# A change to a kernel

A Trainium2 kernel in raw Bass. Each change is traced through the code before it is run; then its result is given, and at the end why.

## The inputs

From the reference program:

~~~python
D_MODEL = 1024
BATCH = 1
SEQ = 256
DEPTH = 2
CHUNK = 64
N_A = DEPTH // 2
N_B = DEPTH - N_A
N_DENSE = (DEPTH + 1) // 2
N_MOE = DEPTH // 2
RET_HEADS = 8
RET_DK = D_MODEL // RET_HEADS
RET_DV = 2 * D_MODEL // RET_HEADS
RET_IN = 2 * RET_HEADS * RET_DK + 2 * RET_HEADS * RET_DV
ROPE_BASE = 10000.0
SB_HEADS = 16
SB_DH = D_MODEL // SB_HEADS
Q_BLOCK = 128
FF_DENSE = 2816
N_EXPERTS = 8
TOP_K = 2
FF_EXPERT = 3584
EPS = 1e-6
kernel_name = "yoco_retention_stickbreaking_moe_adaln"
_drawn_inputs = setup_inputs
def setup_inputs(seed: int = 0) -> dict:
    key = jax.random.key(seed)
    ks = jax.random.split(key, 24)
    D = D_MODEL
    def nrm(k, shape, fan_in, s=1.0):
        return jax.random.normal(k, shape, jnp.float32) * (s * fan_in ** -0.5)
    def gain(k, shape):
        return 1.0 + 0.02 * jax.random.normal(k, shape, jnp.float32)
    x = jax.random.normal(ks[0], (BATCH, SEQ, D), jnp.float32)
    c = jax.random.normal(ks[1], (BATCH, D), jnp.float32)
    offset = jax.random.randint(ks[2], (BATCH, 1), 0, 4096, dtype=jnp.int32)
    positions = offset + jnp.arange(SEQ, dtype=jnp.int32)[None, :]
    return {
        "x": x,
        "c": c,
        "positions": positions,
        "ada_w": nrm(ks[3], (DEPTH, D, 6 * D), D, 0.5),
        "ada_b": 0.02 * jax.random.normal(ks[4], (DEPTH, 6 * D), jnp.float32),
        "norm_mix": gain(ks[5], (DEPTH, D)),
        "norm_ff": gain(ks[6], (DEPTH, D)),
        "ret_w_in": nrm(ks[7], (N_A, D, RET_IN), D),
        "ret_gn": gain(ks[8], (N_A, RET_HEADS * RET_DV)),
        "ret_w_out": nrm(ks[9], (N_A, RET_HEADS * RET_DV, D), RET_HEADS * RET_DV),
        "kv_ada_w": nrm(ks[10], (D, 2 * D), D, 0.5),
        "kv_ada_b": 0.02 * jax.random.normal(ks[11], (2 * D,), jnp.float32),
        "kv_norm": gain(ks[12], (D,)),
        "kv_w": nrm(ks[13], (D, 2 * SB_HEADS * SB_DH), D),
        "sb_w_q": nrm(ks[14], (N_B, D, SB_HEADS * SB_DH), D),
        "sb_w_out": nrm(ks[15], (N_B, SB_HEADS * SB_DH, D), SB_HEADS * SB_DH),
        "ff_w_in": nrm(ks[16], (N_DENSE, D, 2 * FF_DENSE), D),
        "ff_w_out": nrm(ks[17], (N_DENSE, FF_DENSE, D), FF_DENSE),
        "moe_router": nrm(ks[18], (N_MOE, D, N_EXPERTS), D),
        "moe_w_in": nrm(ks[19], (N_MOE, N_EXPERTS, D, 2 * FF_EXPERT), D),
        "moe_w_out": nrm(ks[20], (N_MOE, N_EXPERTS, FF_EXPERT, D), FF_EXPERT),
        "final_norm": gain(ks[21], (D,)),
    }
def setup_inputs(seed=0):
    import zlib
    import numpy as np
    out = dict(_drawn_inputs(seed))
    spreads = {}
    factors = {'norm_mix': 5.543,
     'norm_ff': 4.844,
     'ret_gn': 8.0,
     'kv_ada_b': 6.269,
     'kv_norm': 25.569,
     'final_norm': 7.467}
    for name, (base, spread) in spreads.items():
        noise = np.random.default_rng([zlib.crc32(name.encode()), seed]).standard_normal(out[name].shape)
        drawn = base * np.exp(spread * noise) if base else spread * noise
        out[name] = __import__('jax').numpy.asarray(drawn.astype(out[name].dtype))
    for name, factor in factors.items():
        out[name] = (out[name] * factor).astype(out[name].dtype)
    return out
~~~

## The kernel

This version passes the check below. Parts that the changes do not touch are left out, as marked.

~~~python
from contextlib import ExitStack
import numpy as np
import concourse.bass as bass
from concourse import mybir
P = 128
S = 256
D = 1024
NB = S // P
KC = D // P
TW = 512
RET_HEADS, DK, DV, CHUNK = 8, 128, 256, 64
PAIRS = RET_HEADS // 2
SB_HEADS, DH = 16, 64
FF = 2816
# ... lines 15 to 20 stand in the diff
DMA_SCRATCH = 2048
PAIR_STEPS = 5
HALF = 2048
U_RET = 0
U_OUT = U_RET + 6 * PAIRS
U_FF = U_OUT + 8
U_KV = U_FF + 3 * FT
# ... lines 28 to 34 left out
def trunk(nc, x_d, c_d, pos_d, ada_w, ada_b, norm_mix, norm_ff, ret_w_in, ret_gn, ret_w_out, kv_ada_w,
# ... lines 36 to 39 left out
    ds = bass.ds
    ctx = ExitStack()
    with ctx:
# ... lines 43 to 47 left out
        w_hi = sb("w_hi", [P, RING, HALF], f32r)
        w_lo = sb("w_lo", [P, RING, HALF], f32r)
        x = sb("x", [P, NB, D])
# ... lines 51 to 53 left out
        acc = sb("acc", [P, 2, TW])
        gate_m = sb("gate_m", [P, D])
        gate_f = sb("gate_f", [P, D])
        RA = sb("RA", [P, 8192], f32r)
        FA = sb("FA", [P, 9216])
        ident = sb("ident", [P, P])
        ones = sb("ones", [P, P])
        before = sb("before", [P, P])
        after = sb("after", [P, P])
        slot_no = sb("slot_no", [P, P])
# ... lines 64 to 69 left out
        stat = sb("stat", [P, 64])
# ... lines 71 to 74 left out
        npass_t = sb("npass_t", [P, 1], i32)
        pos_i = sb("pos_i", [P, NB], i32)
        ps = ctx.enter_context(nc.psum_tensor("ps", [P, 8, 512], f32))
        def fa(off, *shape):
            n = int(np.prod(shape))
            v = FA[:, off:off + n]
            if len(shape) == 1:
                return v
            names = "abcd"[:len(shape)]
            return v.rearrange(f"p ({' '.join(names)}) -> p {' '.join(names)}", **dict(zip(names, shape)))
        def ra(off, *shape):
            n = int(np.prod(shape))
            v = RA[:, off:off + n]
            if len(shape) == 1:
                return v
            names = "abcd"[:len(shape)]
            return v.rearrange(f"p ({' '.join(names)}) -> p {' '.join(names)}", **dict(zip(names, shape)))
        qk = fa(0, NB, 512)
        qkr = fa(1024, NB, 512)
        v_t = fa(2048, NB, 512)
        gs = fa(3072, NB, 512)
        r32 = fa(4096, 4, S)
        qkT = fa(5120, 4, S)
        PT = fa(6144, 2, 384)
        decay = fa(6912, 2, 384)
        rope_t = fa(7680, 2, 512)
        rT_hi = ra(0, 16, S)
        rT_lo = ra(4096, 16, S)
        ada_first = raw[:, 4:6, :]
        diag0, diag1 = fa(1024, KC, P), fa(0, KC, P)
        xn = fa(6144, NB, D)
        xn0 = fa(2048, NB, D)
        h32 = fa(6144, KC, S)
        h32_0 = fa(2048, KC, S)
        def h32_at(q):
            return h32_0 if q == 0 else h32
        f_sa = fa(0, NB, FW)
        f_g = fa(512, NB, FW)
        f_tmp = fa(1024, NB, D)
        fT_hi = ra(0, 2, S)
        fT_lo = ra(512, 2, S)
        v_all = fa(0, NB, D)
        qT = fa(2048, KC, S)
        kT = fa(4096, KC, S)
        qk_t = (fa(8192, NB, 512), fa(6144, NB, 512))
        hq_hi = ra(0, KC, S)
        hq_lo = ra(2048, KC, S)
        ada_flat = ada[:, :, :].rearrange("p a b -> p (a b)")
        diag2 = diag3 = ada_flat[:, 3072:4096].rearrange("p (c q) -> p c q", c=KC)
        oT_hi = ra(0, KC, S)
        oT_lo = ra(2048, KC, S)
        def at_buf(c, n):
            src = (FA[:, 6144:9216] if c % 2 == 0 else ada_flat[:, 0:3072])
            off = (c // 2 % 2) * 1536 + n * 768
# ... lines 129 to 148 stand in the diff
        ang, red, kk, tmp_r = (fa(64 + 128 * n, NB, 64) for n in range(4))
        k_int = fa(64 + 128 * 4, NB, 64).bitcast(i32)
        rows = fa(1024, 2, P)
        fnorm = fa(4096, D)
        small_in = sem("small_in"); pos_in = sem("pos_in"); x_in = sem("x_in"); rw_in = sem("rw_in")
        fnorm_in = sem("fnorm_in"); ang_ok = sem("ang_ok"); rs_ok = sem("rs_ok")
        const_ok = sem("const_ok"); pchain = sem("pchain")
        vecT_done = sem("vecT_done"); vec_ok = sem("vec_ok"); cond_ok = sem("cond_ok")
        w_in = [sem(f"w_in{n}") for n in range(RAW)]
        hi_done = sem("hi_done"); lo_done = sem("lo_done"); w_used = sem("w_used")
# ... lines 159 to 179 left out
        sel_ok = sem("sel_ok"); cnt_done = sem("cnt_done"); npass_ok = sem("npass_ok")
        hk_done = sem("hk_done"); hk_hi_ok = sem("hk_hi_ok"); hk_ok = sem("hk_ok"); yg_ok = sem("yg_ok")
        hot_ok = sem("hot_ok"); ga_done = sem("ga_done"); hgh_ok = sem("hgh_ok"); hgl_ok = sem("hgl_ok")
        hgT_done = sem("hgT_done"); ht_ok = sem("ht_ok"); yacc_ok = sem("yacc_ok")
        hotT_done = sem("hotT_done"); hotT_ok = sem("hotT_ok")
        esa_ok = sem("esa_ok"); eg_ok = sem("eg_ok"); eT_done = sem("eT_done")
        eTh_ok = sem("eTh_ok"); eTl_ok = sem("eTl_ok"); yh_ok = sem("yh_ok")
# ... lines 187 to 192 left out
        def _(sp):
            def free(c, m=0):
                if c >= RAW:
                    sp.wait_ge(lo_done, before_half(c - RAW + 1, m))
            def cols_of(w, row, col, n):
                return w[ds(row, 4 * P), ds(col, n)].rearrange("(t p) n -> p t n", p=P)
# ... lines 199 to 203 left out
            def load_half(c, m, w, row, col):
                free(c, m)
                sp.dma_start(slot4(c, 0, TW), cols_of(w, row, col, TW)).then_inc(w_in[c % RAW], 32)
            def load_half2(c, m, w, row, col_a, col_b):
                free(c, m)
                for n, col in enumerate((col_a, col_b)):
                    sp.dma_start(slot4(c, n * FW, FW), cols_of(w, row, col, FW)).then_inc(w_in[c % RAW], 16)
            def load_rows(c, m, w, row):
                free(c, m)
                sp.dma_start(raw[:, c % RAW, :].rearrange("p (t n) -> p t n", t=2),
                             w[ds(row, 2 * P), :].rearrange("(t p) n -> p t n", p=P)).then_inc(w_in[c % RAW], 32)
            def load_ada(u, h, k=0):
                t = u if u < 3 else u + 1
                w, t0 = (ada_w[0], 0) if t < 12 else (kv_ada_w, 12) if t < 16 else (ada_w[1], 16)
                if u > 0:
                    sp.wait_ge(ada_step, 8 * (u - 1) + 4 * (h + 1) + 16 * k)
                sp.dma_start(ada[:, h, :].rearrange("p (t n) -> p t n", t=4),
                             cols_of(w, h * 4 * P, k * 2 * TW + (t - t0) * TW, TW)).then_inc(ada_in[h], 16)
            for row, src in ((0, ada_b[0]), (48, kv_ada_b), (64, ada_b[1])):
                n = src.shape[0] // P
                sp.dma_start(rows[row:row + n, 0, :], src.rearrange("(r c) -> r c", c=P)).then_inc(small_in, 16)
            load_ada(0, 0)
            load_ada(0, 1)
            sp.dma_start(x[:, :, :], x_d[0].rearrange("(b p) d -> p b d", p=P)).then_inc(x_in, 16)
            with nc.allow_non_contiguous_dma(reason="256 positions, one per partition"):
                sp.dma_start(pos_i[:, :], pos_d[0].rearrange("(b p) -> p b", p=P)).then_inc(pos_in, 16)
            sp.dma_start(freq, freq_d.to_broadcast([P, DK // 2])).then_inc(pos_in, 16)
            w_r = ret_w_in[0]
            K0, V0, G0 = RET_HEADS * DK, 2 * RET_HEADS * DK, 2 * RET_HEADS * DK + RET_HEADS * DV
            def load_decay(i):
                sp.dma_start(decay, decay_d[ds(i * P, P), :].rearrange("p (h t) -> p h t", h=2)).then_inc(decay_in, 16)
            for h in range(2):
                sp.dma_start(ada_first[:, h, :].rearrange("p (t n) -> p t n", t=4),
                             cols_of(ada_w[0], h * 4 * P, 3 * TW, TW)).then_inc(first_in, 16)
# ... lines 238 to 244 left out
            sp.wait_ge(first_done, 1)
            load_tile(4, 0, w_r, 0, G0)
            with sp.Fori(0, PAIRS - 1) as k:
# ... lines 248 to 252 left out
                sp.wait_ge(ada_step, 26 + 16 * k)
# ... lines 254 to 259 left out
            for m in range(8):
                load_rows(U_OUT + m, 0, ret_w_out[0], m * 2 * P)
                if m == 2:
                    sp.wait_ge(pt_ok, PAIRS - 1)
# ... lines 264 to 290 left out
            with sp.Fori(0, 3) as k:
# ... lines 292 to 303 left out
            halves = [(kv_w, h, col) for col in (D, D + TW, 0, TW) for h in range(2)]
            halves += [(w, h, t * TW) for w in (sb_w_q[0], sb_w_out[0]) for t in range(2) for h in range(2)]
# ... lines 306 to 314 left out
            def experts(m_pass):
                def load_ab(c, m, e, col):
                    for ab in range(2):
                        load_tile(c + 2 * ab, m, w_ab, e * D, col + ab * FE)
                def load_out(c, m, e, row):
                    for h in range(2):
                        load_rows(c + h, m, w_dn, e * FE + (row + h * 2 * P))
                def later_tiles(e, m):
                    with sp.Fori(0, ET - 1) as k:
                        load_ab(U_MOE + 4, m + k, e, k * TW + TW)
                        load_out(U_MOE + 8, m + k, e, k * TW)
                load_ab(U_MOE, m_pass, 0, 0)
                with sp.Fori(0, NE - 1) as e:
                    m = ET * e + m_pass
                    later_tiles(e, m)
                    load_ab(U_MOE + MOE_U - 2, m, e + 1, 0)
                    load_out(U_MOE + MOE_U + 2, m, e, (ET - 1) * TW)
                m = m_pass + ET * (NE - 1)
                later_tiles(NE - 1, m)
# ... lines 334 to 342 stand in the diff
                sp.dma_start(out_d[0, b * P:(b + 1) * P, :], x[:, b, :]).then_inc(stored, 16)
            sp.wait_ge(stored, NB * 16)
        @block.gpsimd
        def _(pool):
            steps = Chain(pool, pchain)
            steps.link(pool.memset(ones[:, :], 1.0))
            pool.memset(eps[:, :], EPS)
            steps.link(pool.iota(slot_no[:, :], pattern=[[1, P]], base=0, channel_multiplier=0,
                                 allow_small_or_imprecise_dtypes=True))
            pool.affine_select(out=ident[:, :], in_=ones[:, :], compare_op=ALU.is_equal, fill=0.0, base=0,
                               pattern=[[-1, P]], channel_multiplier=1)
            pool.affine_select(out=before[:, :], in_=ones[:, :], compare_op=ALU.is_gt, fill=0.0, base=0,
                               pattern=[[1, P]], channel_multiplier=-1)
            pool.affine_select(out=after[:, :], in_=ones[:, :], compare_op=ALU.is_gt, fill=0.0, base=0,
                               pattern=[[-1, P]], channel_multiplier=1)
            pool.affine_select(out=causal[:, :], in_=ones[:, :], compare_op=ALU.is_gt, fill=0.0, base=0,
                               pattern=[[1, P]], channel_multiplier=-1).then_inc(const_ok, 1)
            def diagonal(g, dg, col, tiles):
                pool.wait_ge(mod_ok, tiles)
                pool.tensor_tensor(dg, ident[:, :].unsqueeze(1).to_broadcast([P, KC, P]),
                                   modc[:, col:col + KC].unsqueeze(2).to_broadcast([P, KC, P]),
                                   ALU.mult).then_inc(diag_ok, 1)
            def rope(i):
# ... lines 366 to 371 left out
                pool.tensor_tensor(ta, t1, cs, ALU.mult)
                steps.link(pool.tensor_tensor(tb, t2, sn, ALU.mult))
                if not isinstance(i, int):
                    pool.wait_ge(qkT_done, i)
                steps.link(pool.tensor_tensor(o1, ta, tb, ALU.subtract))
                pool.tensor_tensor(ta, t1, sn, ALU.mult)
                steps.link(pool.tensor_tensor(tb, t2, cs, ALU.mult))
                pool.tensor_tensor(o2, ta, tb, ALU.add).then_inc(roped, 1)
            pool.wait_ge(rt_ok, 2)
            rope(0)
            with pool.Fori(0, PAIRS - 1) as k:
# ... lines 383 to 391 left out
            for c in range(KC):
                pool.wait_ge(a0_ok, c + 1)
                a = on_diagonal(at_buf(c, 0))
                pool.tensor_tensor(a, a, mask, ALU.mult).then_inc(am_ok, 1)
# ... lines 396 to 398 left out
        def _(pe):
            def passes(out, a_hi, a_lo, b_hi, b_lo, first, last):
                pe.matmul(out, a_hi, b_hi, start=first, stop=False)
                pe.matmul(out, a_hi, b_lo, start=False, stop=False)
                return pe.matmul(out, a_lo, b_hi, start=False, stop=last)
            def landed(c, m, q):
                pe.wait_ge(lo_done, before_half(c, m) + (q + 1))
            def by_rows(c, m, a_hi, a_lo, kc0, blocks, bank0, first, last_one):
                s = c % RING
                for t in range(2):
                    landed(c, m, t)
                    for b in range(blocks):
                        tok = slice(b * P, (b + 1) * P)
                        for n in range(2):
                            cols = slice(t * D + n * TW, t * D + (n + 1) * TW)
                            last = passes(ps[:, bank0 + 2 * b + n, :], a_hi[:, kc0 + t, tok], a_lo[:, kc0 + t, tok],
                                          w_hi[:, s, cols], w_lo[:, s, cols], first and t == 0, last_one and t == 1)
                    last.then_inc(w_used, 1)
# ... lines 417 to 438 left out
            pe.transpose(ps[:, 4, P:P + 48], rows[0:48, 1, :], ident[0:48, 0:48]).then_inc(vecT_done, 1)
# ... lines 440 to 443 left out
            for c in range(4):
                for kc in range(KC):
                    cols = slice(kc % 4 * TW + c * P, kc % 4 * TW + (c + 1) * P)
# ... lines 447 to 459 left out
            def tile(c, m, banks, q=None, a_hi=hT_hi, a_lo=hT_lo):
                for h in range(2):
                    s = (c + h) % RING
                    for t in range(4):
# ... lines 464 to 467 left out
                        kc = 4 * h + t
                        cols = slice(t * TW, (t + 1) * TW)
# ... lines 470 to 473 left out
                        if t % 2:
                            last.then_inc(w_used, 1)
# ... lines 476 to 583 left out
            def transpose_kq(n):
                pe.wait_ge(kv_ev, n + 3)
                bank = 2 * (n % 2)
# ... lines 587 to 633 left out
            def mix_values(c):
# ... lines 635 to 638 left out
                for h in range(2):
                    o = ps[DH * h:DH * (h + 1), 6 + c % 2, :]
                    vc = slice((2 * c + h) * DH, (2 * c + h + 1) * DH)
# ... lines 642 to 662 left out
            for t in range(2):
                for h in range(2):
                    c = U_SBO + 2 * t + h
                    for q in range(4):
                        if q % 2 == 0:
                            landed(c, 0, q // 2)
                        kc, cols = 4 * h + q, slice(q * TW, (q + 1) * TW)
                        for b in range(NB):
                            tok = slice(b * P, (b + 1) * P)
                            last = passes(ps[:, 2 * b + t, :], oT_hi[:, kc, tok], oT_lo[:, kc, tok],
                                          w_hi[:, c % RING, cols], w_lo[:, c % RING, cols], kc == 0, kc == KC - 1)
                        if q % 2:
                            last.then_inc(w_used, 1)
# ... lines 676 to 680 left out
            for b in range(NB):
                for c in range(KC):
                    last = pe.transpose(ps[:, 2 * b + c // 4, (c % 4) * P:(c % 4 + 1) * P],
                                        h32[:, c, b * P:(b + 1) * P], ident[:, :])
            last.then_inc(hk_done, 1)
            pe.wait_ge(rw_in, 16)
            for b in range(NB):
                for kc in range(KC):
                    last = pe.matmul(ps[:, 4, b * NE:(b + 1) * NE], h32[:, kc, b * P:(b + 1) * P], rw[:, kc, :],
                                     start=kc == 0, stop=kc == KC - 1)
            last.then_inc(rt_done, 1)
            pe.wait_ge(sel_ok, 1)
            pe.matmul(ps[:, 5, 0:8], before[:, :], sel[:, 0, :], start=True, stop=True)
            pe.matmul(ps[:, 5, 8:16], ones[:, :], sel[:, 0, :], start=True, stop=False)
            pe.matmul(ps[:, 5, 8:16], before[:, :], sel[:, 1, :], start=False, stop=True)
            pe.matmul(ps[:, 5, 16:24], ones[:, :], sel[:, 0, :], start=True, stop=False)
            pe.matmul(ps[:, 5, 16:24], ones[:, :], sel[:, 1, :], start=False, stop=True).then_inc(cnt_done, 1)
            def up(c, m, bank):
                for h in range(2):
                    s = (c + h) % RING
                    for t in range(4):
# ... lines 702 to 738 stand in the diff
                pe.wait_ge(hotT_ok, ne + 1)
                for b in range(NB):
                    for n in range(2):
                        o, cols = ps[:, 6 - 2 * b + n, :], slice(n * TW, (n + 1) * TW)
                        pe.matmul(o, hotT[:, b * P:(b + 1) * P], y_hi[:, cols], start=True, stop=False)
                        last = pe.matmul(o, hotT[:, b * P:(b + 1) * P], y_lo[:, cols], start=False, stop=True)
                    last.then_inc(scat_done, 1)
            def step(j, me, ne, more=True):
                c, n = U_MOE + 4 + RAW * (j - 1), me + j
                pe.wait_ge(eg_ok, n)
# ... lines 749 to 755 left out
                    transpose_gathered(ne + 1)
                if j == ET + 1:
                    pe.wait_ge(yacc_ok, NB * (ne + 1))
                down(c + 4, me, n - 1, j == 1 or j == ET + 1, j == ET)
                if j == ET - 2 and more:
                    gather(ne + 1)
                transpose_product(n)
# ... lines 763 to 769 stand in the diff
                    gather(NE * p)
                transpose_gathered(NE * p)
                pe.wait_ge(hgl_ok, NE * p + 1)
                up(U_MOE, m0, 0)
                up(U_MOE + 2, m0, 1)
                transpose_product(m0)
                step(1, m0, NE * p)
                with pe.Fori(0, NE - 1) as e:
                    ne = NE * p + e
# ... lines 779 to 783 left out
                ne = NE * p + (NE - 1)
# ... lines 785 to 790 left out
        def _(act):
            steps = Chain(act, achain)
            def split_quarters(c, m, first, end):
                for n in range(first, end):
                    cn, cols = c + n // 2, slice(n % 2 * HALF // 2, (n % 2 + 1) * HALF // 2)
                    if n == first or n % 2 == 0:
                        act.wait_ge(w_in[cn % RAW], 32 * (cn // RAW + 1) + 32 * m)
                    if cn >= RING:
                        act.wait_ge(w_used, before_half(cn - RING, m) + (n % 2 + 1))
                    act.activation(w_hi[:, cn % RING, cols], raw[:, cn % RAW, cols], ACT.Copy).then_inc(hi_done, 1)
            def split(c, m=0):
                split_quarters(c, m, 0, 2)
            def root_mean_square(n):
                act.activation(stat[:, 18:19], eps[:, :], ACT.Sqrt)
                for b in range(NB):
                    if 0 < n < 4:
                        act.wait_ge(x_ok, NB * (n - 1) + b + 1)
                    if n == 4 and b == 0:
                        act.wait_ge(yacc_ok, NB * NE * npass)
                    act.activation((xn0 if n == 0 else xn)[:, b, :], x[:, b, :], ACT.Square,
                                   accum_out=stat[:, b:b + 1]).then_inc(ss_ok, 1)
                act.wait_ge(ss_ok, NB * (n + 1))
                act.activation(stat[:, 4:6], stat[:, 0:2], ACT.Sqrt, bias=eps[:, :], scale=1.0 / D).then_inc(rs_ok, 1)
            def head_roots(i):
                act.wait_ge(var_ok, i + 1)
                act.activation(stat[:, 24:28], mv[:, :, 1], ACT.Sqrt, bias=eps[:, :]).then_inc(sd_ok, 1)
            def modulate(q, n, shift, hT_free, dst=hT_hi):
                def bank(i):
# ... lines 819 to 823 left out
                    for c in (2 * i, 2 * i + 1):
                        ins = act.activation(h32_at(q)[:, c, :], ps[:, i, (c % 2) * S:(c % 2 + 1) * S], ACT.Identity,
                                             bias=modc[:, shift + c:shift + c + 1], scale=scol[:, q, c:c + 1])
                    ins.then_inc(h32a_ok, 1)
                def high(i):
                    act.wait_ge(h32b_ok if i % 2 else h32a_ok, 2 * q + i // 2 + 1)
                    if hT_free and i == 0:
                        act.wait_ge(w_used, before_half(hT_free))
                    act.activation(dst[:, 2 * i:2 * i + 2, :], h32_at(q)[:, 2 * i:2 * i + 2, :], ACT.Copy)\
# ... lines 833 to 841 left out
            def gate_out(g, tile, bank):
                act.wait_ge(gbc_done, g + 1)
                act.activation(tile[:, :].rearrange("p (n q) -> p n q", n=2), ps[:, bank:bank + 2, :],
                               ACT.Copy).then_inc(gbc_ev, 1)
# ... lines 846 to 852 left out
            act.activation(cond[:, :], vec[:, V_C:V_C + KC], ACT.Silu).then_inc(cond_ok, 1)
# ... lines 854 to 862 left out
            def high_r(i):
                act.wait_ge(r32_ok, i + 1)
                act.activation(rT_hi[:, ds(i * 4, 4), :], r32, ACT.Copy).then_inc(rTh_ok, 1)
            def pair_of_heads(i, m):
# ... lines 867 to 872 left out
                act.wait_ge(w_used, before_half(2, m))
                act.activation(qk, ps[:, 0:2, :], ACT.Copy).then_inc(qk_ev, 1)
# ... lines 875 to 880 left out
                act.wait_ge(w_used, before_half(4, m))
                act.activation(v_t, ps[:, 2:4, :], ACT.Copy).then_inc(v_ev, 1)
# ... lines 883 to 893 left out
                act.wait_ge(w_used, before_half(6, m))
                act.activation(gs, ps[:, 2:4, :], ACT.Silu).then_inc(gs_ok, 1)
# ... lines 896 to 913 left out
            def ff_act(j, c, m):
                act.wait_ge(w_used, before_half(c, m))
                if not (isinstance(j, int) and j == 0):
                    act.wait_ge(fg_ok, j)
                act.activation(f_sa, ps[:, 0:2, 0:FW], ACT.Silu).then_inc(fsa_ok, 1)
            def ff_high(j):
                act.wait_ge(fT_done, j + 1)
                act.activation(fT_hi.rearrange("p c s -> p (c s)"), ps[:, 2, :], ACT.Copy).then_inc(fTh_ok, 1)
# ... lines 922 to 936 left out
            def tile_out(n, dst):
                act.wait_ge(w_used, before_half(U_KV + 2 * n + 2))
                bank = 4 + 2 * (n % 2)
                act.activation(dst, ps[:, bank:bank + 2, :], ACT.Copy).then_inc(kv_ev, 1)
            def kq_out(n):
                act.wait_ge(kqT_done, n + 1)
                bank = 2 * (n % 2)
# ... lines 944 to 947 left out
            tile_out(0, v_all[:, :, 0:TW])
            split_quarters(U_KV, 0, 9, 13)
            tile_out(1, v_all[:, :, TW:D])
# ... lines 951 to 965 left out
            def decline(c):
# ... lines 967 to 972 left out
                steps.link(act.activation(b0, ps[:, 2 * (c % 3):2 * (c % 3) + 2, 0:384], ACT.Abs))
# ... lines 974 to 980 left out
            def high_o(c):
                act.wait_ge(av_done, c + 1)
                act.activation(oT_hi[:, c, :], ps[:, 6 + c % 2, 0:S], ACT.Copy).then_inc(oh_ok, 1)
# ... lines 984 to 1000 left out
            gate_out(3, gate_f, 6)
            root_mean_square(3)
            split(U_MOE)
            modulate(4, 3, FF1 + SH, 0, None)
            split(U_MOE + 1)
            act.wait_ge(hk_done, 1)
            act.activation(hk_hi.rearrange("p b (n q) -> p (b n) q", n=2), ps[:, 0:4, :], ACT.Copy)\
               .then_inc(hk_hi_ok, 1)
            split(U_MOE + 2)
            act.wait_ge(dm_ok, 1)
# ... lines 1011 to 1026 stand in the diff
                act.activation(y_hi, y32, ACT.Copy).then_inc(yh_ok, 1)
            def step(j, me, ne, more=True):
                c, n = U_MOE + 4 + RAW * (j - 1), me + j
                split_quarters(c, me, 5, 9)
                act.wait_ge(eg_ok, n)
                tile_silu(n, c + 2, me)
                split_quarters(c, me, 9, 12)
                if j < ET - 1 or more:
                    split_quarters(c, me, 12, 14)
                    if j == ET - 1:
                        gathered_high(ne + 1)
                    split_quarters(c, me, 14, 17)
                tile_high(n)
                if j == ET:
# ... lines 1041 to 1051 stand in the diff
                    for h in range(3):
                        split(U_MOE + h, m0)
                gathered_out(NE * p)
                gathered_high(NE * p)
                split(U_MOE + 3, m0)
                tile_silu(m0, U_MOE + 2, m0)
                split_quarters(U_MOE + 4, m0, 0, 5)
                tile_high(m0)
                step(1, m0, NE * p)
                with act.Fori(0, NE - 1) as e:
                    ne = NE * p + e
# ... lines 1063 to 1065 left out
                ne = NE * p + (NE - 1)
# ... lines 1067 to 1074 left out
        def _(dve):
            steps = Chain(dve, vchain)
            v = nc.vector
            def split_quarters(c, m, first, end):
                for n in range(first, end):
                    cn, cols = c + n // 2, slice(n % 2 * HALF // 2, (n % 2 + 1) * HALF // 2)
                    dve.wait_ge(hi_done, before_half(cn, m) + (n % 2 + 1))
                    v.tensor_tensor(w_lo[:, cn % RING, cols], raw[:, cn % RAW, cols],
                                    w_hi[:, cn % RING, cols].bitcast(f32), ALU.subtract).then_inc(lo_done, 1)
            def split(c, m=0):
                split_quarters(c, m, 0, 2)
            def ada_steps(u, first, end, k=0):
                a, k8 = acc[:, u % 2, :], 16 * k
                for kc in range(first, end):
                    h, cols = kc // 4, slice(kc % 4 * TW, (kc % 4 + 1) * TW)
                    if kc == 0 and u >= 2:
                        dve.wait_ge(acc_red, u - 1 + 2 * k)
                    if kc % 4 == 0:
                        dve.wait_ge(ada_in[h], 16 * (u + 1) + 32 * k)
                    if kc == 0:
                        ins = v.tensor_scalar(a, ada[:, h, cols], cond[:, 0:1], None, ALU.mult)
                    else:
                        dve.wait_ge(ada_step, 8 * u + kc + k8)
                        ins = v.scalar_tensor_tensor(a, ada[:, h, cols], cond[:, kc:kc + 1], a, ALU.mult, ALU.add)
                    ins.then_inc(ada_step, 1)
# ... lines 1100 to 1107 left out
            def mod_out(u, bank, k=0):
# ... lines 1109 to 1112 left out
                steps.link(v.tensor_reduce(tsum[:, :], ps[:, bank, :].rearrange("p (c q) -> p c q", c=4), AX.X, ALU.add))
                col = slice(4 * t, 4 * t + 4) if isinstance(k, int) and k == 0 else ds(8 * k + 4 * t, 4)
                v.tensor_tensor(modc[:, col], tsum[:, :], vec[:, col], ALU.add).then_inc(mod_ok, 1)
            def scale_col(q, at_scale, gain, tiles):
                dve.wait_ge(mod_ok, tiles)
                v.scalar_tensor_tensor(scol[:, q, :], modc[:, at_scale:at_scale + KC], 1.0, vec[:, gain:gain + KC],
                                       ALU.add, ALU.mult).then_inc(scol_ok, 1)
            def normed(n):
                dve.wait_ge(rs_ok, n + 1)
                steps.link(v.reciprocal(stat[:, 6:8], stat[:, 4:6]))
                for b in range(NB):
                    v.tensor_scalar((xn0 if n == 0 else xn)[:, b, :], x[:, b, :], stat[:, 6 + b:7 + b], None,
                                    ALU.mult).then_inc(xn_ok, 1)
            def modulate(q, n, shift, dst=hT_lo, hi=hT_hi):
                def bank(i):
# ... lines 1128 to 1132 left out
                    for c in (2 * i, 2 * i + 1):
                        ins = v.tensor_scalar(h32_at(q)[:, c, :], ps[:, i, (c % 2) * S:(c % 2 + 1) * S],
                                              scol[:, q, c:c + 1], modc[:, shift + c:shift + c + 1], ALU.mult, ALU.add)
                    ins.then_inc(h32b_ok, 1)
# ... lines 1137 to 1148 left out
            def add_gated(bank, gate, tmp):
                for b in range(NB):
# ... lines 1151 to 1153 left out
                    v.tensor_tensor(x[:, b, :], x[:, b, :], tmp[:, b, :], ALU.add).then_inc(x_ok, 1)
# ... lines 1155 to 1160 left out
            for b in range(NB):
                ins = v.tensor_scalar(ang[:, b, :], freq, stat[:, 8 + b:9 + b], None, ALU.mult)
# ... lines 1163 to 1175 left out
            v.tensor_scalar(tmp_r, tmp_r, -1.0, float(np.pi / 2), ALU.mult, ALU.add).then_inc(ang_ok, 1)
# ... lines 1177 to 1182 left out
            v.tensor_tensor(modc[:, 12:16], ps[:, 5, 0:4], vec[:, 12:16], ALU.add).then_inc(first_ok, 1)
# ... lines 1184 to 1190 left out
            def low_r(i):
                dve.wait_ge(outT_done, i + 1)
                for c in range(4):
                    col = V_GN + 4 * i + c
                    sc_ap = vec[:, col:col + 1] if isinstance(i, int) else vec[:, ds(4 * i + (V_GN + c), 1)]
                    ins = v.tensor_scalar(r32[:, c, :], ps[:, 6 + c // 2, (c % 2) * S:(c % 2 + 1) * S], sc_ap, None,
                                          ALU.mult)
                ins.then_inc(r32_ok, 1)
# ... lines 1199 to 1201 left out
            def decayed(i):
                dve.wait_ge(sc_done, i + 1)
                dve.wait_ge(decay_in, 16 * i + 16)
                v.tensor_tensor(PT, ps[:, 6:8, 0:384], decay, ALU.mult).then_inc(pt_ok, 1)
            def group_norm(i):
                dve.wait_ge(pv_done, i + 1)
                for b in range(NB):
                    for hd in range(2):
                        n = 2 * b + hd
                        ins = v.bn_stats(stat[:, 40 + 6 * n:46 + 6 * n],
# ... lines 1212 to 1214 left out
                for n in range(4):
                    ins = v.bn_aggr(mv[:, n, :], stat[:, 40 + 6 * n:46 + 6 * n])
                ins.then_inc(var_ok, 1)
                dve.wait_ge(var_ok, i + 1)
                dve.wait_ge(gs_ok, i + 1)
                for n in range(4):
                    b, hd = n // 2, n % 2
                    cols = slice(hd * DV, (hd + 1) * DV)
                    ins = v.scalar_tensor_tensor(gs[:, b, cols], ps[:, 4 + b, cols], mv[:, n, 0:1], gs[:, b, cols],
# ... lines 1224 to 1227 left out
                for n in range(4):
                    b, hd = n // 2, n % 2
                    cols = slice(hd * DV, (hd + 1) * DV)
                    ins = v.tensor_scalar(gs[:, b, cols], gs[:, b, cols], stat[:, 28 + n:29 + n], None, ALU.mult)
                ins.then_inc(r_ok, 1)
# ... lines 1233 to 1267 left out
            dve.wait_ge(w_used, before_half(U_FF))
# ... lines 1269 to 1275 left out
            def ff_product(j):
# ... lines 1277 to 1279 left out
                v.tensor_tensor(f_g, ps[:, 0:2, FW:2 * FW], f_sa, ALU.mult).then_inc(fg_ok, 1)
# ... lines 1281 to 1305 left out
            dve.wait_ge(w_used, before_half(U_KV))
# ... lines 1307 to 1319 left out
            def softplus(c):
# ... lines 1321 to 1323 left out
                steps.link(v.scalar_tensor_tensor(b1, z, 0.0, b0, ALU.max, ALU.add))
                v.tensor_tensor(b0, z, b1, ALU.subtract).then_inc(z_used, 1)
                dve.wait_ge(z_used, c + 1)
                v.tensor_tensor(on_diagonal(b1), on_diagonal(b1), mask, ALU.mult).then_inc(lm_ok, 1)
# ... lines 1328 to 1348 left out
            dve.wait_ge(w_used, before_half(U_MOE))
# ... lines 1350 to 1357 left out
            v.tensor_tensor(hk_lo.rearrange("p b (n q) -> p (b n) q", n=2), ps[:, 0:4, :],
                            hk_hi.rearrange("p b (n q) -> p (b n) q", n=2).bitcast(f32), ALU.subtract).then_inc(hk_ok, 1)
            dve.wait_ge(rt_done, 1)
            steps.link(v.tensor_copy(logit, ps[:, 4, 0:2 * NE].rearrange("p (b e) -> p b e", b=NB)))
            for b in range(NB):
                ins = v.max(mx[:, b, :], logit[:, b, :])
            steps.link(ins)
            v.tensor_tensor(stat[:, 32:34], mx[:, :, 1], mx[:, :, 0], ALU.subtract).then_inc(dm_ok, 1)
            for b in range(NB):
                ins = v.max_index(ridx[:, b, :], mx[:, b, :], logit[:, b, :])
            steps.link(ins)
            steps.link(v.tensor_copy(stat[:, 36:40].rearrange("p (b k) -> p b k", b=NB), ridx[:, :, 0:2]))
            for b in range(NB):
                for k2, oh in enumerate((oh1, oh2)):
                    ins = v.tensor_scalar(oh[:, b, :], slot_no[:, 0:NE], stat[:, 36 + 2 * b + k2:37 + 2 * b + k2], None,
                                          ALU.is_equal)
            steps.link(ins)
            v.tensor_tensor(sel, oh1, oh2, ALU.add).then_inc(sel_ok, 1)
            dve.wait_ge(ex_ok, 1)
            steps.link(v.tensor_scalar(stat[:, 10:12], stat[:, 34:36], 1.0, None, ALU.add))
            steps.link(v.reciprocal(stat[:, 12:14], stat[:, 10:12]))
            steps.link(v.tensor_tensor(stat[:, 14:16], stat[:, 12:14], stat[:, 34:36], ALU.mult))
            for b in range(NB):
                ins = v.tensor_scalar(gate_e[:, b, :], oh1[:, b, :], stat[:, 12 + b:13 + b], None, ALU.mult)
            steps.link(ins)
            for b in range(NB):
                ins = v.scalar_tensor_tensor(gate_e[:, b, :], oh2[:, b, :], stat[:, 14 + b:15 + b], gate_e[:, b, :],
                                             ALU.mult, ALU.add)
            steps.link(ins)
# ... lines 1387 to 1417 stand in the diff
            def accumulate(ne, e):
                for b in range(NB):
                    dve.wait_ge(scat_done, NB * ne + b + 1)
                    xb = x[:, b, :].rearrange("p (n q) -> p n q", n=2)
                    v.scalar_tensor_tensor(xb, ps[:, 6 - 2 * b:8 - 2 * b, :], gate_e[:, b, ds(e, 1)], xb,
                                           ALU.mult, ALU.add).then_inc(yacc_ok, 1)
            def step(j, me, ne, e, more=True):
# ... lines 1425 to 1437 left out
                    split_quarters(c, me, 14, 17)
                if j == ET:
                    y_gated(ne, c + 6, me)
                tile_low(n)
                if j == ET:
                    y_low(ne)
                if j == ET - 3 and more:
# ... lines 1445 to 1451 stand in the diff
                m0 = NE * ET * p
                with dve.If(p):
                    for h in range(3):
                        split(U_MOE + h, m0)
                    one_hot(NE * p, 0)
                gathered_low(NE * p)
                split(U_MOE + 3, m0)
# ... lines 1459 to 1462 left out
                step(1, m0, NE * p, 0)
                with dve.Fori(0, NE - 1) as e:
                    ne = NE * p + e
                    me = ET * ne
                    for j in range(2, ET + 2):
                        step(j, me, ne, e)
                ne = NE * p + (NE - 1)
                me = ET * ne
                for j in range(2, ET):
                    step(j, me, ne, NE - 1, more=False)
                split(U_MOE + MOE_U - 2, me)
                split(U_MOE + MOE_U - 1, me)
# ... lines 1475 to 1481 stand in the diff
            steps.link(v.reciprocal(stat[:, 6:8], stat[:, 4:6]))
            for b in range(NB):
                v.scalar_tensor_tensor(x[:, b, :], x[:, b, :], stat[:, 6 + b:7 + b], fnorm, ALU.mult,
                                       ALU.mult).then_inc(o_ok, 1)
class Chain:
    def __init__(self, engine, semaphore):
        self.engine, self.semaphore, self.n, self.base, self.kept = engine, semaphore, 0, 0, []
    def link(self, instruction):
        self.n += 1
        instruction.then_inc(self.semaphore, 1)
        self.engine.wait_ge(self.semaphore, self.base + self.n)
# ... lines 1493 to 1510 left out
def kernel(**inputs):
# ... lines 1512 to 1521 left out
    out = nc.dram_tensor("out_x", (1, S, D), mybir.dt.float32, kind="ExternalOutput").ap()
# ... lines 1523 to 1525 left out
~~~

## The check

Each version is built for the chip and then run in the instruction-level simulator with its race detector on. The run must end, and the outputs must be finite and agree with the reference within bounds. A version can fail by a data race, a semaphore race, a deadlock, NaN or inf, wrong values, a read of memory that it has not written, or a refusal by the build. The simulator fills memory that was never written with NaN and refuses most reads of bytes that still belong to an earlier tile.

## Change 1, to the kernel above

~~~diff
--- before.py
+++ after.py
@@ -15,6 +15,7 @@
 FW = 256
 FT = FF // FW
 NE, FE = 8, 3584
+CAP, SWEEPS = 96, 3
 ET = FE // TW
 EPS = 1e-6
 RAW, RING = 6, 3
@@ -129,20 +130,20 @@
             return src[:, off:off + 768].rearrange("p (h t) -> p h t", h=2)
         def on_diagonal(buf):
             return buf.rearrange("p h (t q) -> p h t q", q=P)[:, :, 0:3:2, :]
-        y32 = fa(0, D)
-        e_sa = fa(2048, TW)
-        e_g = fa(2560, TW)
-        ht = fa(5120, D)
+        y32 = fa(0, D)[0:CAP]
+        e_sa = fa(2048, TW)[0:CAP]
+        e_g = fa(2560, TW)[0:CAP]
+        ht = fa(5120, D)[0:CAP]
         hk_hi = hT_hi[:, :, :].rearrange("p c s -> p (c s)").rearrange("p (b d) -> p b d", b=NB)
         hk_lo = hT_lo[:, :, :].rearrange("p c s -> p (c s)").rearrange("p (b d) -> p b d", b=NB)
-        hg_hi = ra(0, KC, P)
-        hg_lo = ra(1024, KC, P)
-        eT_hi = ra(2048, 4, P)
-        eT_lo = ra(2560, 4, P)
-        hot = ra(3072, NB, P)
-        hotT = ra(3328, S)
-        y_hi = ra(3584, D)
-        y_lo = ra(4608, D)
+        hg_hi = ra(0, KC, CAP)
+        hg_lo = ra(1024, KC, CAP)
+        eT_hi = ra(2048, 4, CAP)
+        eT_lo = ra(2560, 4, CAP)
+        hot = ra(3072, NB, CAP)
+        hotT = ra(3328, S)[0:CAP]
+        y_hi = ra(3584, D)[0:CAP]
+        y_lo = ra(4608, D)[0:CAP]
         logit, gate_e, sel, slot, oh1, oh2, mx = (fa(3072 + 16 * n, NB, NE) for n in range(7))
         rw = fa(3328, KC, NE)
         freq = FA[:, 0:64]
@@ -334,9 +335,9 @@
                 load_out(U_MOE + MOE_U - 2, m, NE - 1, (ET - 1) * TW)
             experts(0)
             sp.wait_ge(npass_ok, 1)
-            npass = sp.value_load(npass_t[0:1, 0:1], min_val=1, max_val=2)
-            with sp.If(npass - 1):
-                experts(NE * ET)
+            npass = sp.value_load(npass_t[0:1, 0:1], min_val=1, max_val=SWEEPS)
+            with sp.Fori(1, npass) as p:
+                experts(NE * ET * p)
             sp.dma_start(fnorm, final_norm.rearrange("(a d) -> a d", a=1).to_broadcast([P, D])).then_inc(fnorm_in, 16)
             for b in range(NB):
                 sp.wait_ge(o_ok, b + 1)
@@ -702,37 +703,46 @@
                         if t % 2 == 0:
                             landed(c + h, m, t // 2)
                         kc, cols = 4 * h + t, slice(t * TW, (t + 1) * TW)
-                        last = passes(ps[:, bank, :], hg_hi[:, kc, :], hg_lo[:, kc, :], w_hi[:, s, cols],
+                        last = passes(ps[0:CAP, bank, :], hg_hi[:, kc, :], hg_lo[:, kc, :], w_hi[:, s, cols],
                                       w_lo[:, s, cols], kc == 0, kc == KC - 1)
                         if t % 2:
                             last.then_inc(w_used, 1)
             def down(c, m, n, first, last_one):
                 pe.wait_ge(eTl_ok, n + 1)
                 for h in range(2):
-                    by_rows(c + h, m, eT_hi, eT_lo, 2 * h, 1, 4, first and h == 0, last_one and h == 1)
+                    s = (c + h) % RING
+                    for t in range(2):
+                        landed(c + h, m, t)
+                        for k in range(2):
+                            cols = slice(t * D + k * TW, t * D + (k + 1) * TW)
+                            last = passes(ps[0:CAP, 4 + k, :], eT_hi[:, 2 * h + t, :], eT_lo[:, 2 * h + t, :],
+                                          w_hi[:, s, cols], w_lo[:, s, cols], first and h == 0 and t == 0,
+                                          last_one and h == 1 and t == 1)
+                        last.then_inc(w_used, 1)
             def transpose_product(n):
                 pe.wait_ge(eg_ok, n + 1)
                 for c in range(4):
-                    last = pe.transpose(ps[:, 2, c * P:(c + 1) * P], e_g[:, c * P:(c + 1) * P], ident[:, :])
+                    last = pe.transpose(ps[:, 2, c * CAP:(c + 1) * CAP], e_g[:, c * P:(c + 1) * P],
+                                        ident[0:CAP, 0:CAP])
                 last.then_inc(eT_done, 1)
             def gather(ne):
                 pe.wait_ge(hot_ok, ne + 1)
                 for n in range(2):
                     cols = slice(n * TW, (n + 1) * TW)
                     for b in range(NB):
-                        pe.matmul(ps[:, 6 + n, :], hot[:, b, :], hk_hi[:, b, cols], start=b == 0, stop=False)
-                        last = pe.matmul(ps[:, 6 + n, :], hot[:, b, :], hk_lo[:, b, cols], start=False,
+                        pe.matmul(ps[0:CAP, 6 + n, :], hot[:, b, :], hk_hi[:, b, cols], start=b == 0, stop=False)
+                        last = pe.matmul(ps[0:CAP, 6 + n, :], hot[:, b, :], hk_lo[:, b, cols], start=False,
                                          stop=b == NB - 1)
                 last.then_inc(ga_done, 1)
             def transpose_gathered(ne):
                 pe.wait_ge(ht_ok, ne + 1)
                 for c in range(KC):
-                    last = pe.transpose(ps[:, 6 + c // 4, (c % 4) * P:(c % 4 + 1) * P], ht[:, c * P:(c + 1) * P],
-                                        ident[:, :])
+                    last = pe.transpose(ps[:, 6 + c // 4, (c % 4) * CAP:(c % 4 + 1) * CAP], ht[:, c * P:(c + 1) * P],
+                                        ident[0:CAP, 0:CAP])
                 last.then_inc(hgT_done, 1)
             def transpose_hot():
                 for b in range(NB):
-                    last = pe.transpose(ps[:, 3, b * P:(b + 1) * P], hot[:, b, :].bitcast(f32), ident[:, :])
+                    last = pe.transpose(ps[0:CAP, 3, b * P:(b + 1) * P], hot[:, b, :].bitcast(f32), ident[:, :])
                 last.then_inc(hotT_done, 1)
             def scatter(ne):
                 pe.wait_ge(yl_ok, ne + 1)
@@ -763,7 +773,7 @@
             pe.wait_ge(hk_ok, 1)
             gather(0)
             pe.wait_ge(npass_ok, 1)
-            npass = pe.value_load(npass_t[0:1, 0:1], min_val=1, max_val=2)
+            npass = pe.value_load(npass_t[0:1, 0:1], min_val=1, max_val=SWEEPS)
             with pe.Fori(0, npass) as p:
                 m0 = NE * ET * p
                 with pe.If(p):
@@ -1011,16 +1021,16 @@
             act.activation(stat[:, 34:36], stat[:, 32:34], ACT.Exp).then_inc(ex_ok, 1)
             def tile_silu(n, c, m):
                 act.wait_ge(w_used, before_half(c, m))
-                act.activation(e_sa, ps[:, 0, :], ACT.Silu).then_inc(esa_ok, 1)
+                act.activation(e_sa, ps[0:CAP, 0, :], ACT.Silu).then_inc(esa_ok, 1)
             def tile_high(n):
                 act.wait_ge(eT_done, n + 1)
-                act.activation(eT_hi.rearrange("p c s -> p (c s)"), ps[:, 2, :], ACT.Copy).then_inc(eTh_ok, 1)
+                act.activation(eT_hi.rearrange("p c s -> p (c s)"), ps[:, 2, 0:4 * CAP], ACT.Copy).then_inc(eTh_ok, 1)
             def gathered_out(ne):
                 act.wait_ge(ga_done, ne + 1)
-                act.activation(ht.rearrange("p (n q) -> p n q", n=2), ps[:, 6:8, :], ACT.Copy).then_inc(ht_ok, 1)
+                act.activation(ht.rearrange("p (n q) -> p n q", n=2), ps[0:CAP, 6:8, :], ACT.Copy).then_inc(ht_ok, 1)
             def gathered_high(ne):
                 act.wait_ge(hgT_done, ne + 1)
-                act.activation(hg_hi.rearrange("p (n c) s -> p n (c s)", n=2), ps[:, 6:8, :], ACT.Copy)\
+                act.activation(hg_hi.rearrange("p (n c) s -> p n (c s)", n=2), ps[:, 6:8, 0:4 * CAP], ACT.Copy)\
                    .then_inc(hgh_ok, 1)
             def y_high(ne):
                 act.wait_ge(yg_ok, ne + 1)
@@ -1041,11 +1051,11 @@
                     y_high(ne)
                 if j == 2:
                     act.wait_ge(hotT_done, ne + 1)
-                    act.activation(hotT, ps[:, 3, 0:S], ACT.Copy).then_inc(hotT_ok, 1)
+                    act.activation(hotT, ps[0:CAP, 3, 0:S], ACT.Copy).then_inc(hotT_ok, 1)
                 if j == ET - 2 and more:
                     gathered_out(ne + 1)
             act.wait_ge(npass_ok, 1)
-            npass = act.value_load(npass_t[0:1, 0:1], min_val=1, max_val=2)
+            npass = act.value_load(npass_t[0:1, 0:1], min_val=1, max_val=SWEEPS)
             with act.Fori(0, npass) as p:
                 m0 = NE * ET * p
                 with act.If(p):
@@ -1387,31 +1397,33 @@
             dve.wait_ge(cnt_done, 1)
             def one_hot(ne, e):
                 for b in range(NB):
-                    ins = v.tensor_scalar(hot[:, b, :], slot_no[:, :], slot[:, b, ds(e, 1)], sel[:, b, ds(e, 1)],
+                    ins = v.tensor_scalar(hot[:, b, :], slot_no[:, 0:CAP], slot[:, b, ds(e, 1)], sel[:, b, ds(e, 1)],
                                           ALU.is_equal, ALU.mult)
                 ins.then_inc(hot_ok, 1)
             steps.link(v.tensor_copy(slot, ps[:, 5, 0:2 * NE].rearrange("p (b e) -> p b e", b=NB)))
             one_hot(0, 0)
             steps.link(v.tensor_reduce(stat[:, 16:17], ps[:, 5, 2 * NE:3 * NE], AX.X, ALU.max))
-            v.tensor_scalar(npass_t[:, :], stat[:, 16:17], float(P), 1.0, ALU.is_gt, ALU.add).then_inc(npass_ok, 1)
+            steps.link(v.tensor_scalar(stat[:, 20:21], stat[:, 16:17], float(CAP), 1.0, ALU.is_gt, ALU.add))
+            v.scalar_tensor_tensor(npass_t[:, :], stat[:, 16:17], float(2 * CAP), stat[:, 20:21], ALU.is_gt,
+                                   ALU.add).then_inc(npass_ok, 1)
             split(U_MOE + 2)
             def tile_product(n, c, m):
                 dve.wait_ge(esa_ok, n + 1)
                 dve.wait_ge(w_used, before_half(c, m))
-                v.tensor_tensor(e_g, ps[:, 1, :], e_sa, ALU.mult).then_inc(eg_ok, 1)
+                v.tensor_tensor(e_g, ps[0:CAP, 1, :], e_sa, ALU.mult).then_inc(eg_ok, 1)
             def tile_low(n):
                 dve.wait_ge(eTh_ok, n + 1)
-                v.tensor_tensor(eT_lo.rearrange("p c s -> p (c s)"), ps[:, 2, :],
+                v.tensor_tensor(eT_lo.rearrange("p c s -> p (c s)"), ps[:, 2, 0:4 * CAP],
                                 eT_hi.rearrange("p c s -> p (c s)").bitcast(f32), ALU.subtract).then_inc(eTl_ok, 1)
             def gathered_low(ne):
                 dve.wait_ge(hgh_ok, ne + 1)
-                v.tensor_tensor(hg_lo.rearrange("p (n c) s -> p n (c s)", n=2), ps[:, 6:8, :],
+                v.tensor_tensor(hg_lo.rearrange("p (n c) s -> p n (c s)", n=2), ps[:, 6:8, 0:4 * CAP],
                                 hg_hi.rearrange("p (n c) s -> p n (c s)", n=2).bitcast(f32),
                                 ALU.subtract).then_inc(hgl_ok, 1)
             def y_gated(ne, c, m):
                 dve.wait_ge(w_used, before_half(c, m))
-                v.tensor_tensor(y32.rearrange("p (n q) -> p n q", n=2), ps[:, 4:6, :],
-                                gate_f[:, :].rearrange("p (n q) -> p n q", n=2), ALU.mult).then_inc(yg_ok, 1)
+                v.tensor_tensor(y32.rearrange("p (n q) -> p n q", n=2), ps[0:CAP, 4:6, :],
+                                gate_f[0:CAP, :].rearrange("p (n q) -> p n q", n=2), ALU.mult).then_inc(yg_ok, 1)
             def y_low(ne):
                 dve.wait_ge(yh_ok, ne + 1)
                 v.tensor_tensor(y_lo, y32, y_hi.bitcast(f32), ALU.subtract).then_inc(yl_ok, 1)
@@ -1445,7 +1457,7 @@
                     dve.wait_ge(hotT_done, ne + 1)
                     one_hot(ne + 1, e + 1)
             dve.wait_ge(npass_ok, 1)
-            npass = dve.value_load(npass_t[0:1, 0:1], min_val=1, max_val=2)
+            npass = dve.value_load(npass_t[0:1, 0:1], min_val=1, max_val=SWEEPS)
             dve.wait_ge(gbc_ev, 4)
             with dve.Fori(0, npass) as p:
                 steps.enter(p, 1)
@@ -1475,7 +1487,7 @@
                 y_gated(ne, U_MOE + MOE_U, me)
                 y_low(ne)
                 accumulate(ne, NE - 1)
-                steps.link(v.tensor_scalar(slot, slot, -float(P), None, ALU.add))
+                steps.link(v.tensor_scalar(slot, slot, -float(CAP), None, ALU.add))
                 steps.leave(npass)
             dve.wait_ge(fnorm_in, 16)
             dve.wait_ge(rs_ok, 5)
~~~

### Trace

1. Hunks in order.
- Constants: `CAP, SWEEPS = 96, 3`.
- Views: `y32`, `e_sa`, `e_g`, `ht`, `hotT`, `y_hi` and `y_lo` are cut to partitions 0..95. `hg_hi/lo`, `eT_hi/lo` and `hot` get 96 columns in the last dimension.
- SP: `If(npass - 1)` becomes `Fori(1, npass)` with `experts(NE * ET * p)`.
- PE: `up`, `down`, `transpose_product`, `gather`, `transpose_gathered` and `transpose_hot` take 96-wide forms in banks 0..7. `down` is written out instead of calling `by_rows`.
- PE, ACT, DVE: `max_val=SWEEPS`.
- ACT: evacuations of banks 0, 2, 3 and 6:8 are cut to 96 partitions or 384 columns.
- DVE: `one_hot` compares with `slot_no[:, 0:CAP]`. The pass count gains one linked instruction and uses `stat[:, 20:21]`. The product and low parts are cut. `slot` falls by 96 per pass.

2. Capacity. There are 256 tokens and an expert can receive each token once, so a count is at most 256. Three passes hold 3*96 = 288. The count is `1 + (max > 96) + (max > 192)`: a maximum of 96 gives 1, 97 gives 2, 192 gives 2, 193 gives 3. Slots 0..95 go in pass 0. After `slot - 96`, slots 96..191 match 0..95 in pass 1, and 192..255 match in pass 2. Served slots turn negative and never match again. `sel` masks experts not chosen. Every token is served exactly once by each expert chosen for it.

3. Computing `npass_t`. The reduce into `stat[:, 16:17]` is linked. The new `tensor_scalar` into `stat[:, 20:21]` is linked too, so the `scalar_tensor_tensor` that reads column 20 as in1 starts after that write has completed. The Trainium skill's VectorE page says the pipeline drain does not make a same-engine read-after-write safe; this wait supplies the order. The operation is (stat16 > 192) + stat20, an integer in 1..3, within `max_val=3`. Is column 20 live elsewhere? Printed users are 0:2, 4:8, 8:10, 10:16, 16, 18, 24:28, 28:32, 32:40 and 40:64. None covers 20; left-out lines cannot be judged.

4. Does the extra link disturb the Chain? `link` adds one to `self.n`, attaches the increment, and waits for `base + n`. The addition stands before the pass loop. `steps.enter(p, 1)` still describes one link in the loop body, the `slot` subtraction. `enter` and `leave` are left out, but the body's link number is unchanged.

5. View sizes. `hg_hi` spans 8*96 = 768 of 1024 words, `eT_hi` 4*96 = 384 of 512, and `hot` 2*96 = 192 of 256. Offsets stay, so nothing newly overlaps. `ra(0, KC, CAP)` slices exactly the product, so the rearrange divides.

6. `up`: the stationary operand `hg_hi[:, kc, :]` is [128, 96], the moving one [128, 512], and the output `ps[0:CAP, bank, :]` is [96, 512], one bank. The first pass has start at kc 0, which clears three quadrants. All later accumulating writes cover the same 96 partitions. `tile_silu` reads `ps[0:CAP, 0, :]` into 96-row `e_sa`. `tile_product` reads bank 1 with `e_sa` into 96-row `e_g`. Shapes agree.

7. `transpose_product`: the input `e_g[:, c*P:(c+1)*P]` is [96, 128], the identity [96, 96], and the output [128, 96] lands at columns 0, 96, 192 and 288, ending at 384. A top-left block of `ident` is an identity; an earlier transpose uses `ident[0:48, 0:48]` likewise. `tile_high` and `tile_low` read `ps[:, 2, 0:384]`, exactly the written columns, against `eT` views that flatten to 384. No unwritten column is read.

8. `down` against the old call: old banks were 4 + n, row blocks 2h + t, start when `first and h == 0` and t = 0, stop when `last_one and h == 1` and t = 1. The new text gives the same, for k = 0, 1. It calls `landed` once per (h, t) and increments `w_used` once per (h, t), four per `down`, as before. The start flag is given once in each of banks 4 and 5 per group, and the sum over tiles j = 1..7 covers partitions 0..95 throughout.

9. `y_gated` reads `ps[0:CAP, 4:6, :]` and `gate_f[0:CAP, :]` into 96-row `y32`. `y_high` copies `y32` to `y_hi`, and `y_low` subtracts; all have 96 rows. `scatter` is unchanged text: `hotT[:, b*P:(b+1)*P]` is [96, 128] and `y_hi[:, cols]` [96, 512], so contraction is over 96 and the output is all 128 tokens. Could scatter meet stale bits in quadrant 3 of banks 4 and 5, which `down` no longer writes? Its first matmul in each bank has `start=True` over 128 partitions, and the Trainium skill's PSUM page says such a matmul clears the bank over every quadrant written. Stale bits are harmless.

10. Gather and its transposes: `hot[:, b, :]` is [128, 96], giving [96, 512] in banks 6 and 7. `gathered_out` copies `ps[0:CAP, 6:8, :]` to 96-row `ht`. Eight transposes then write [128, 96], four to a bank, columns 0..383. `gathered_high` and `gathered_low` read `ps[:, 6:8, 0:384]` against [128, 2, 384]. `transpose_hot` sends [128, 96] through the full identity into `ps[0:CAP, 3, b*P:(b+1)*P]`, 256 columns over two blocks, and ACT reads `ps[0:CAP, 3, 0:S]` into 96-row `hotT`. All operands start at partition 0, so no quadrant mismatch arises, and no GpSimd or DMA touches PSUM.

11. SP loop. For npass = 1 the range 1..1 must run no trip; otherwise 56 extra steps would load with no consumer. The code asks for an empty range, and the Trainium skill does not say how the builder lowers one. For npass = 2, p = 1 gives m_pass = 56, the same as the old constant. For npass = 3, p = 2 gives 112, matching `m0 = NE * ET * p` on the other engines. Inside, `m = ET * e + m_pass` and `m + k` add registers; `later_tiles` already took a register m. The consumers' wait is `32 * (cn // RAW + 1) + 32 * m`, so `w_in` advances 32 per step, reaching about 5400 for 168 steps. SP now nests three loops, p, e and k; register demand rises by p and its product, and the register budget is not printed.

12. Pass boundaries. PE, ACT and DVE use `If(p)`, which has to hold for p = 2 as well; reaching it needs an expert with over 192 tokens. The mean is 512/8 = 64, so two passes or one are expected. `one_hot(NE * p, 0)` in pass 1 reads the lowered `slot`, after the link on the subtraction. `root_mean_square(4)` waits for `NB * NE * npass` increments of `yacc_ok`, and each pass gives 2*8, so the count follows the new npass.

13. Weighing. Shapes, written regions, accumulation flags, increment counts and slot arithmetic agree. The riskiest new reads are the narrow PSUM evacuations, closed by `ps[:, 2, 0:4 * CAP]` and `ps[:, 6:8, 0:4 * CAP]` matching the packed transposes. The residual risk is the builder's handling of SP's nested register loop with a possibly empty range. The forecast is a pass.

Verdict before the run: it passes the check (chance of passing: 83 in 100).

### Result

The version deadlocked.

~~~text
DeadlockException: Deadlock detected!
simulate(): machine quiescent with 5 timeline(s) still parked — deadlock:
  The program has branches, so an instruction said to be still to come may never run.
  Core 0: SP is stuck at I-8617 (FusedRegOps, just before kernel.py:207): lo_done (Sem119) is 834 and must be >= 836. DVE I-7638 (TensorTensor, kernel.py:1092) would have added 1, but DVE has gone past it and it hasn't run.
  Core 0: ACT is stuck at I-8550 (EventSemaphore, just after kernel.py:823): barrier_Pool_Activation_PE_DVE_SP_release (Sem97) is 0 and must be >= 1. PL I-8559 (EventSemaphore) would add 4, but comes 1 instruction after I-8558, where PL is stuck.
  Core 0: PL is stuck at I-8558 (EventSemaphore, just after kernel.py:363): barrier_Pool_Activation_PE_DVE_SP_gather (Sem96) is 2 and must be >= 4. SP I-8555 (Drain, just after kernel.py:344) would add 1, but comes 65 instructions after I-8617, where SP is stuck; 1 more instruction would add to it.
  Core 0: PE is stuck at I-8552 (EventSemaphore): barrier_Pool_Activation_PE_DVE_SP_release (Sem97) is 0 and must be >= 1. PL I-8559 (EventSemaphore) would add 4, but comes 1 instruction after I-8558, where PL is stuck.
  Core 0: DVE is stuck at I-8537 (EventSemaphore, just before kernel.py:1494): fnorm_in (Sem104) is 0 and must be >= 16. SP I-968 (DMACopy, kernel.py:341) would add 16, but comes 61 instructions after I-8617, where SP is stuck.
~~~

## Trying a fix

Step 11 found this hazard: SP's `Fori(1, npass)` entered its body at npass = 1. `lo_done` ended at 834, one pass's total, while SP's surplus load waits for 836 and never reaches `fnorm_in`. The repair must skip that loop when npass is 1.

~~~diff
--- before.py
+++ after.py
@@ -337,6 +337,7 @@
             sp.wait_ge(npass_ok, 1)
             npass = sp.value_load(npass_t[0:1, 0:1], min_val=1, max_val=SWEEPS)
-            with sp.Fori(1, npass) as p:
-                experts(NE * ET * p)
+            with sp.If(npass - 1):
+                with sp.Fori(1, npass) as p:
+                    experts(NE * ET * p)
             sp.dma_start(fnorm, final_norm.rearrange("(a d) -> a d", a=1).to_broadcast([P, D])).then_inc(fnorm_in, 16)
             for b in range(NB):
~~~

For npass = 1 the `If`, a form the passing kernel used, skips the loop, so SP goes on to `fnorm_in` and the output stores. For 2 or 3 the loop has at least one trip and makes the passes the other engines consume. The new risks are one more level of nesting and a value fault in the tail that the deadlock hid. Both look small, because every compute engine had already finished its expert pass. Chance of passing: 91 in 100.

The patched version passed the check.

The run confirms the skip at `npass` 1. Trips at 2 or 3 were not exercised, and the patched version was not run on a chip. The patch cures the fault and keeps the 96-row passes; no other printed `Fori` can be empty. The cause's "one pass's total" is loose: 834 holds 162 increments from before the experts and 672 from the pass. The forecast's "every compute engine" is too wide, since Pool has no expert pass.

## Why change 1 failed

By inference from the runs, a `Fori` with a register bound runs its body once before its bound can end it, so a range that may be empty needs its own guard. Before the change `with sp.If(npass - 1):` was that guard, and SP had no loop over passes. A chip running the failing instructions would hang too (not run), since no engine would ever add the missing increments.

The trace in hindsight. Step 11 asked the right question and left it open: "For npass = 1 the range 1..1 must run no trip", then "The code asks for an empty range". Step 13 ranked it only as residual risk, and its forecast of a pass was false. The case is not a rare one: step 12 itself put the mean count at 64 tokens per expert and allowed for a single pass.

The printed code gave a warning. The old line `with sp.If(npass - 1):` covered exactly this case. Every other printed `Fori` has at least one trip: `PAIRS - 1`, 3, `ET - 1`, `NE - 1`, and `Fori(0, npass)` with `min_val=1`. The changed line is the only printed one that can be empty. Assuming one trip, the six `RAW` slots fill and the seventh load waits for ever.

Step 11's worry about registers for three nested loops is not borne out: the patched version keeps that nest and was built. Its "about 5400" for `w_in` counts only the 168 expert steps: the 81 loads before them bring the largest value to about 5800, which plays no part in this failure. Steps 2 and 5 to 10, on capacity and shapes, are not contradicted by the result.

To carry over. When a guarded block becomes a loop over a runtime bound, check the smallest bound the data can give, and do not count on an equal start and end to skip the body: here it was entered, and SP stuck inside it. Compare the trip counts of producer and consumer engines at that value.
